# A change to a kernel

A Trainium2 kernel in Tile. Each change is traced through the code before it is run; then its result is given, and at the end why.

## The inputs

From the reference program:

~~~python
D_MODEL = 1024
BATCH = 1
SEQ = 512
DEPTH = 2
CHUNK = 64
Q_BLOCK = 128
HEAD_DIM = 64
N_HEADS_TOTAL = D_MODEL // HEAD_DIM
N_HEADS_B = N_HEADS_TOTAL // 4
N_HEADS_A = (N_HEADS_TOTAL - N_HEADS_B) // 2
N_HEADS_C = N_HEADS_TOTAL - N_HEADS_A - N_HEADS_B
DIFF_QK_DIM = HEAD_DIM // 2
DIFF_V_DIM = HEAD_DIM
WIDTH_A = N_HEADS_A * HEAD_DIM
WIDTH_B = N_HEADS_B * DIFF_V_DIM
WIDTH_C = N_HEADS_C * HEAD_DIM
B_QK_WIDTH = N_HEADS_B * 2 * DIFF_QK_DIM
D_MIX = WIDTH_A + WIDTH_B + WIDTH_C
IN_COLS = 3 * WIDTH_A + 2 * B_QK_WIDTH + WIDTH_B + 3 * WIDTH_C
LEFT_CHUNKS = 8
BAND = (LEFT_CHUNKS + 1) * CHUNK
REL_CLIP = 128
D_FF = 2816
NORM_EPS = 1e-6
NEG_INF = -1e30
FFN_RESIDUAL_WEIGHT = 0.5
N_META = 16
GROUP_HEAD_DIM = 64
D_MIX_2 = D_MODEL
ATTN_HEADS = 8
ATTN_HEAD_DIM = 64
D_ATTN = ATTN_HEADS * ATTN_HEAD_DIM
D_CONV = D_MIX_2 // 4
D_SC = D_MIX_2 - D_ATTN - D_CONV
CONV_KERNEL = 31
SC_KERNEL = 3
FFN_KERNEL = 3
RMS_EPS = 1e-6
LN_EPS = 1e-5
D_IN = sum(IN_SPLITS)
def setup_inputs(seed=0):
    out = dict(first_inputs(seed))
    for name, value in second_inputs(seed + 1).items():
        if name != "x":
            out[name + "_2"] = value
    return out
def setup_inputs(seed=0):
    import zlib
    import numpy as np
    out = dict(_drawn_inputs(seed))
    spreads = {}
    factors = {'diff_lambda_q1': 2.984,
     'diff_lambda_k1': 7.104,
     'a_dw_b_2': 4.28,
     'a_ln_g_2': 2.871,
     'a_ln_b_2': 8.0}
    for name, (base, spread) in spreads.items():
        noise = np.random.default_rng([zlib.crc32(name.encode()), seed]).standard_normal(out[name].shape)
        drawn = base * np.exp(spread * noise) if base else spread * noise
        out[name] = __import__('jax').numpy.asarray(drawn.astype(out[name].dtype))
    for name, factor in factors.items():
        out[name] = (out[name] * factor).astype(out[name].dtype)
    return out
~~~

## The kernel

This version passes the check below. Parts that the changes do not touch are left out, as marked.

~~~python
from contextlib import ExitStack
import math
import concourse.bass as bass
import concourse.tile as tile
from concourse import mybir
from concourse._compat import with_exitstack
F32 = mybir.dt.float32
F32R = mybir.dt.float32r
BF16 = mybir.dt.bfloat16
ACTF = mybir.ActivationFunctionType
ALU = mybir.AluOpType
PSUM = bass.MemoryType.PSUM
D = 1024
KC = 8
DFF = 2816
NFF = 22
T0 = 16
TALL = 528
# ... lines 19 to 22 left out
BIG = 1e30
# ... lines 24 to 40 left out
def block_stack_kernel(ctx: ExitStack, tc: tile.TileContext, x_in, meta_in, vec_in, lam_in, wup1, wdn1, wqk1,
                       wv1, wo1, strip_a, wqk2, wv2, wcv2, wpw2, wo2, wup2, wdn2, c_ident, c_stripb,
                       c_cmask, c_fstrip, c_tri, c_sel, c_selc, out, n_sub=99):
    nc = tc.nc
    act, dve, pe, pool = nc.scalar, nc.vector, nc.tensor, nc.gpsimd
    one = ctx.enter_context(tc.tile_pool(name="one", bufs=1))
    wp = ctx.enter_context(tc.tile_pool(name="wp", bufs=1))
    hp = ctx.enter_context(tc.tile_pool(name="hp", bufs=42))
    sp = ctx.enter_context(tc.tile_pool(name="sp", bufs=6))
    ps = ctx.enter_context(tc.tile_pool(name="ps", bufs=1, space=PSUM))
    def half(dt=F32, name="h"):
        return hp.tile([128, HB], dt, tag="h", name=name)
    small_bufs = {"mn": 8, "ls": 6, "rl": 6, "rt": 6, "rt_s": 4, "lf": 6, "nl": 4}
    def small(shape, name="sm"):
        return sp.tile(shape, F32, tag=name, bufs=small_bufs.get(name, 2), name=name)
    bank_tags = {"acc": 3, "s": 2, "t": 2, "o": 1}
# ... lines 57 to 67 stand in the diff
    identb = one.tile([128, 128], BF16, name="identb")
    cmask = one.tile([128, 128], BF16, name="cmask")
    onec = one.tile([128, 1], F32, name="onec")
    zeroc = one.tile([128, 1], F32, name="zeroc")
    epsc = one.tile([128, 2], F32, name="epsc")
    sel2 = one.tile([128, 2], F32, name="sel2")
    selc = one.tile([128, 8], F32, name="selc")
    lamc = one.tile([128, 2 * DEPTH], F32, name="lamc")
    def V(name, l, i=0, n=1):
        c = VCOL[name, l] + i
        return vec[:, c:c + n]
    def wunit(src, n):
        raw = wp.tile([128, 1056], F32, tag="wr", bufs=2, name="wr")
        nc.sync.dma_start(out=raw[:, :n], in_=src)
        hi = wp.tile([128, 1056], F32R, tag="wh", bufs=4, name="wh")
        act.activation(out=hi[:, :n], in_=raw[:, :n], func=ACTF.Copy)
        lo = wp.tile([128, 1056], F32R, tag="wl", bufs=4, name="wl")
        dve.tensor_tensor(out=lo[:, :n], in0=raw[:, :n], in1=hi[:, :n].bitcast(F32), op=ALU.subtract)
        return hi, lo
    def mm3(o, w, wsl, x, xsl, start, stop):
        wh, wl = w
        xh, xl = x
        pe.matmul(out=o, lhsT=wh[wsl], rhs=xh[xsl], start=start, stop=False)
        pe.matmul(out=o, lhsT=wh[wsl], rhs=xl[xsl], start=False, stop=False)
        pe.matmul(out=o, lhsT=wl[wsl], rhs=xh[xsl], start=False, stop=stop)
# ... lines 93 to 106 left out
    HALF = {b: (Half(0, b), Half(1, b)) for b in (1, 2)}
    def rows_to_rb(h, acc, dest_sbuf, scale, eps_col):
        nb = 3 if h.meta else 2
        st = bank("t")
# ... lines 111 to 114 left out
        sq = small([128, 3], "rt_s")
        act.activation(out=sq[:, :nb], in_=st[:, :nb], func=ACTF.Sqrt, scale=scale,
                       bias=epsc[:, eps_col:eps_col + 1])
        r = small([128, 3], "rt")
        dve.reciprocal(out=r[:, :nb], in_=sq[:, :nb])
# ... lines 120 to 131 left out
        rb = half(name="rb")
# ... lines 133 to 141 left out
    def split_half(opnd, h, g, chunk_hook=None):
        acc = None
        for c in range(KC):
# ... lines 145 to 147 left out
            gs = g(c)
# ... lines 149 to 154 left out
        for c in range(KC):
            xs = xT[:, c, h.g]
            sq = half(name="sq")
            act.activation(out=sq[:, h.c], in_=xs, func=ACTF.Square)
            if acc is None:
                acc = sq
            else:
                dve.tensor_tensor(out=acc[:, h.c], in0=acc[:, h.c], in1=sq[:, h.c], op=ALU.add)
        opnd.r[h.i], opnd.rb[h.i] = rows_to_rb(h, acc, True, 1.0 / D, 0)
# ... lines 164 to 168 left out
    def evac_out(res, h, c, p):
        sq = half(name="sqo")
        act.activation(out=sq[:, h.c], in_=p[:, h.c], func=ACTF.Square)
        f = half(name="f")
        act.activation(out=f[:, h.c], in_=p[:, h.c], func=ACTF.Copy, scale=res.gpost(c))
        res.f[h.i, c] = f
        if h.i not in res.acc:
            res.acc[h.i] = sq
        else:
            a = res.acc[h.i]
            dve.tensor_tensor(out=a[:, h.c], in0=a[:, h.c], in1=sq[:, h.c], op=ALU.add)
    def boundary(res, h, opnd, hn, gnext):
        _, rp = rows_to_rb(h, res.acc[h.i], False, 1.0 / D, 0)
        def upd(c):
            f = res.f[h.i, c]
            dve.tensor_tensor(out=f[:, h.c], in0=f[:, h.c], in1=rp[:, h.c], op=ALU.mult)
            dve.tensor_tensor(out=xT[:, c, h.g], in0=xT[:, c, h.g], in1=f[:, h.c], op=ALU.add)
        if opnd is None:
            for c in range(KC):
                upd(c)
                nc.sync.dma_start(out=out[:, c, h.lo - T0 if h.i else 0:h.hi - T0],
# ... lines 190 to 202 stand in the diff
        hid = {}
        with ExitStack() as st:
            fp = st.enter_context(tc.tile_pool(name="fp", bufs=1))
            def full(dt=F32, name="fz"):
                return fp.tile([128, TALL], dt, tag="fz", bufs=4, name=name)
            def hidden(ft):
                if ft not in hid:
                    hid[ft] = (fp.tile([128, TALL], F32R, tag="hid", bufs=44, name="hh"),
# ... lines 211 to 213 left out
            def evac1(key, h, p):
                ft, is_up = key
# ... lines 216 to 227 left out
            def evac2(key, h, p):
                ft, is_up = key
# ... lines 230 to 251 left out
            evac = evac1 if conv_w is None else evac2
# ... lines 253 to 264 left out
            res = Result(gpost)
# ... lines 266 to 274 left out
            for ft in range(KC - 2):
                pp = [abank(True), abank(True)]
# ... lines 277 to 282 left out
            fa, fb = KC - 2, KC - 1
            ws = {}
# ... lines 285 to 295 left out
            evac_out(res, H[1], fb, p)
            p = abank(True)
            for n, j in enumerate((2, 0, 1)):
                w = ws[fa, 2] if j == 2 else dn_unit(fa, j)
                dn_mm(w, j, H[1], p, n == 0, n == 2)
            evac_out(res, H[1], fa, p)
            boundary(res, H[1], nxt[1], HN[1], nxt[2])
# ... lines 303 to 327 stand in the diff
            sc = scale(key)
            t = half(name="qt")
            dve.tensor_tensor(out=t[:, h.c], in0=p[:, h.c], in1=opnd.rb[h.i][:, h.c], op=ALU.mult)
            act.activation(out=qh[:, h.g], in_=t[:, h.c], func=ACTF.Copy, scale=sc)
            dve.scalar_tensor_tensor(out=ql[:, h.g], in0=t[:, h.c], scalar=sc, in1=qh[:, h.g].bitcast(F32),
                                     op0=ALU.mult, op1=ALU.subtract)
        return evac
    def v_proj(opnd, us, tbs, width, get_v, extra=None):
        for (h, a, b, rcol) in tbs:
# ... lines 337 to 346 left out
            vt = get_v(a)
# ... lines 348 to 356 left out
    def mmqk(o, q, qs, k, ks, p0, kk, extra=None):
# ... lines 358 to 366 left out
    def head_rows(h):
        return slice(64 * (h % 2), 64 * (h % 2) + 64)
    UP, DN = slice(0, 64), slice(64, 128)
    def mixer1(l, opnd, gpost, nxt):
        H = HALF[1]
        li = 0.8 - 0.6 * math.exp(-0.3 * l)
        with ExitStack() as st:
            mp = st.enter_context(tc.tile_pool(name="mp", bufs=1))
            def L(dt=F32R, name="L"):
                return mp.tile([128, TALL], dt, tag="L", bufs=18, name=name)
            def work(name="w"):
                return mp.tile([128, 512], F32, tag="wk", bufs=4, name=name)
            def strip():
                return mp.tile([128, 512], F32, tag="st", bufs=2, name="strip")
            Y = {}
            def ytile(c):
                if c not in Y:
                    Y[c] = (mp.tile([128, TALL], F32R, tag="Y", bufs=16, name="yh"),
                            mp.tile([128, TALL], F32R, tag="Y", bufs=16, name="yl"))
                return Y[c]
            def proj_pair(g):
                dst = {0: (L(name="qh"), L(name="ql")), 1: (L(name="kh"), L(name="kl"))}
                qs = 0.125 if g < 3 else (-(32.0 ** -0.5) if g < 5 else -0.125)
                ev = qk_evac(opnd, dst, lambda key: qs if key == 0 else 1.0)
                for j in range(2):
                    lin_group([(j, wunit(wqk1[l, 2 * g + j], KC * 128))], opnd, H, ev, False)
                return dst
            def proj_first():
                dsts, units = {}, []
                for g in range(2):
                    dsts[g] = {j: (L(name="qh"), L(name="ql")) for j in range(2)}
# ... lines 398 to 404 stand in the diff
                us = [wunit(wv1[l, g, j], 4 * 256) for j in range(2)]
                def get(a):
                    vt[g, (a - T0) // 128] = t = mp.tile([128, 512], F32R, tag="L", bufs=18, name="v")
                    return t
                v_proj(opnd, us, [(h, a, b, j) for h in H for j, (a, b) in enumerate(h.tb)], 256, get)
            def vsl(hv, tb):
                return vt[hv // 4, tb][:, (hv % 4) * 128:(hv % 4) * 128 + 128]
            def transposed(src, n, pt, qb):
                nk = n // 128
                tp = bank("t")
                for kb in range(nk):
                    pe.transpose(tp[:, kb * 128:kb * 128 + 128], src[:, kb * 128:kb * 128 + 128], ident)
                ph, pl = pt
# ... lines 418 to 422 left out
            def new_pt():
                return (mp.tile([128, 4, 256], F32R, tag="pt", bufs=4, name="pth"),
                        mp.tile([128, 4, 256], F32R, tag="pt", bufs=4, name="ptl"))
            def pv(hv, pr, pt):
                o = bank("o")
                nk = 2 * pr + 2
                for kb in range(nk):
                    q0 = 128 if kb == nk - 1 else 0
                    for j in range(2):
                        pe.matmul(out=o[:, q0:256], lhsT=vsl(hv, kb), rhs=pt[j][:, kb, q0:256],
                                  start=kb == 0 and j == 0, stop=kb == nk - 1 and j == 1)
                return o
            def y_out(o, h, c, pr):
                a = head_rows(h)
                yh, yl = ytile(c)
                cs = slice(T0 + 256 * pr, T0 + 256 * pr + 256)
                act.activation(out=yh[a, cs], in_=o[UP, 0:256], func=ACTF.Copy)
                t = half(name="ot")
                dve.tensor_tensor(out=t[UP, 0:256], in0=o[UP, 0:256], in1=yh[a, cs].bitcast(F32), op=ALU.subtract)
                dve.tensor_tensor(out=yl[a, cs], in0=t[UP, 0:256], in1=o[DN, 0:256], op=ALU.add)
# ... lines 443 to 451 stand in the diff
                            s = bank("s")
                            mmqk(s[:, :n], d[0], qcols(qb), d[1], slice(T0, T0 + n), p0, 64,
                                 [(s[:, n - 128:n], identb, cmask)])
                            be = work("be")
                            act.activation(out=be[:, :n], in_=s[:, :n], func=ACTF.Sigmoid)
                            nb = work("nb")
                            act.activation(out=nb[:, :n], in_=s[:, :n], func=ACTF.Sigmoid, scale=-1.0)
# ... lines 459 to 464 left out
            def softmax_part(s, n, stp, sc_out):
                mn = small([128, 1], "mn")
                dve.tensor_tensor_reduce(out=sc_out[:, :n], in0=s[:, :n], in1=stp[:, 512 - n:512], scale=1.0,
                                         scalar=3.0e38, op0=ALU.add, op1=ALU.min, accum_out=mn)
                lsum = small([128, 1], "ls")
                act.activation(out=sc_out[:, :n], in_=sc_out[:, :n], func=ACTF.Exp, scale=-1.0, bias=mn,
                               accum_out=lsum)
# ... lines 472 to 484 stand in the diff
                            s = bank("s")
                            mmqk(s[:, :n], d[0], qcols(qb), d[1], slice(T0, T0 + n), p0, 64)
                            sc = work("sc")
                            rl = softmax_part(s, n, stp, sc)
                            dve.tensor_scalar(out=sc[:, :n], in0=sc[:, :n], scalar1=rl, scalar2=None, op0=ALU.mult)
                            transposed(sc, n, pt, qb)
                        y_out(pv(10 + h, pr, pt), h, g, pr)
            def att_b(g, d, yb):
                for h in (2 * g, 2 * g + 1):
# ... lines 494 to 496 left out
                    for pr in range(2):
                        pt = new_pt()
                        for qb in (2 * pr, 2 * pr + 1):
                            n = 128 * (qb + 1)
                            sc, rl = [], []
# ... lines 502 to 518 left out
            def subln(g, yb):
                sq = work("bsq")
# ... lines 521 to 525 left out
                rs = small([128, 8], "bs")
                act.activation(out=rs, in_=st_[:, 0:8], func=ACTF.Sqrt, scale=1.0 / 64, bias=epsc[:, 0:1])
                r = small([128, 8], "br")
                dve.reciprocal(out=r, in_=rs)
                for hf in range(2):
                    rp = bank("t")
                    for j in range(2):
                        tb = 2 * hf + j
                        R = half(name="bR")
                        dve.tensor_copy(out=R[:, 0:128].rearrange("p (a b) -> p a b", a=2),
                                        in_=r[:, 2 * tb:2 * tb + 2].unsqueeze(2).to_broadcast([128, 2, 64]))
                        pe.transpose(rp[:, j * 128:j * 128 + 128], R[:, 0:128], ident)
                    yh, yl = ytile(3 + g)
                    cs = slice(T0 + 256 * hf, T0 + 256 * hf + 256)
                    t = half(name="bn")
                    dve.scalar_tensor_tensor(out=t[:, 0:256], in0=yb[:, cs], scalar=V("diff_subln_g", l),
                                             in1=rp[:, 0:256], op0=ALU.mult, op1=ALU.mult)
                    act.activation(out=yh[:, cs], in_=t[:, 0:256], func=ACTF.Copy, scale=1.0 - li)
                    dve.scalar_tensor_tensor(out=yl[:, cs], in0=t[:, 0:256], scalar=1.0 - li,
                                             in1=yh[:, cs].bitcast(F32), op0=ALU.mult, op1=ALU.subtract)
            d = {}
            dd = proj_first()
            d[0], d[1] = dd[0], dd[1]
            proj_v(0)
            att_c(0, d[0])
            d[2] = proj_pair(2)
            proj_v(1)
            att_c(1, d[1])
            d[3] = proj_pair(3)
            att_c(2, d[2])
            d[4] = proj_pair(4)
            proj_v(2)
            yb = [None, None]
            for i in range(2):
                yb[i] = mp.tile([128, TALL], F32, tag="L", bufs=18, name="yb")
                att_b(i, d[3 + i], yb[i])
# ... lines 562 to 601 stand in the diff
                tb = 0 if a == 0 else (a - 16) // 128 + 1
                f = small([128, 8], "lf")
                lf[tb] = f
                t = small([128, 8], "lft")
                dve.scalar_tensor_tensor(out=t[:n], in0=p[:n, 256:264], scalar=r, in1=V("b_forget_2", l, 0, 8)[:n],
                                         op0=ALU.mult, op1=ALU.add)
                e = small([128, 8], "lfe")
                act.activation(out=e[:n], in_=t[:n], func=ACTF.Abs)
                act.activation(out=e[:n], in_=e[:n], func=ACTF.Exp, scale=-1.0)
                act.activation(out=e[:n], in_=e[:n], func=ACTF.Ln, bias=1.0)
                dve.scalar_tensor_tensor(out=f[:n], in0=t[:n], scalar=0.0, in1=e[:n], op0=ALU.min, op1=ALU.subtract)
            def proj_v(g):
                w = 264 if g == 0 else 256
# ... lines 615 to 621 stand in the diff
            def vsl(h, tb):
                m = TB[tb][1] - TB[tb][0]
                return vt[h // 4, tb][:m, (h % 4) * 128:(h % 4) * 128 + 128]
            def build_f():
                tri = work("tri")
                nc.sync.dma_start(out=tri, in_=c_tri)
                FA = mp.tile([128, TALL], F32R, tag="F", bufs=2, name="FA")
                FB = mp.tile([128, TALL], F32R, tag="F", bufs=2, name="FB")
# ... lines 630 to 639 left out
                for (c0, c1) in ((0, HB), (HB, TALL)):
# ... lines 641 to 646 left out
                                  start=n == 0, stop=n == len(tbs) - 1)
                    m = c1 - c0
                    act.activation(out=FA[0:8, c0:c1], in_=p[0:8, :m], func=ACTF.Copy)
                    act.activation(out=FB[64:72, c0:c1], in_=p[0:8, :m], func=ACTF.Copy)
                    dve.tensor_tensor(out=FA[32:40, c0:c1], in0=p[0:8, :m], in1=FA[0:8, c0:c1].bitcast(F32),
                                      op=ALU.subtract)
# ... lines 653 to 667 stand in the diff
                        pt = [mp.tile([128, nkb, W], F32R, tag="pt", bufs=4, name="pt") for _ in range(2)]
                        for qb in ((0, 1, 2) if pr == 0 else (3, 4)):
                            a, b = TB[qb]
                            m, n = b - a, b
                            sc = work("sc")
                            segs = [(0, n)] if n <= 512 else [(0, HB), (HB, n)]
# ... lines 674 to 691 left out
                            rl = small([128, 1], "rl")
# ... lines 693 to 697 left out
                            t0 = bank("t") if qb == 4 else None
# ... lines 699 to 701 left out
                            for kb in range(1, qb + 1):
                                pe.transpose(tp[:, (kb - 1) * 128:kb * 128], sc[:m, TB[kb][0]:TB[kb][1]], ident[:m, :m])
                            act.activation(out=pt[0][0:16, 0, q0:q0 + m], in_=tm[0:16, off:off + m], func=ACTF.Copy)
                            dve.tensor_tensor(out=pt[1][0:16, 0, q0:q0 + m], in0=tm[0:16, off:off + m],
                                              in1=pt[0][0:16, 0, q0:q0 + m].bitcast(F32), op=ALU.subtract)
                            if qb:
                                tv = tp[:, :qb * 128].rearrange("p (a b) -> p a b", b=128)
                                po = pt[0][:, 1:qb + 1, q0:q0 + 128]
# ... lines 710 to 715 stand in the diff
                            q0 = max(TB[kb][0] - g0, 0)
                            for j in range(2):
                                pe.matmul(out=o[:, q0:W], lhsT=vsl(h, kb), rhs=pt[j][:km, kb, q0:W],
# ... lines 719 to 746 stand in the diff
                        pe.matmul(out=mu[:, :h.n], lhsT=onesm[:, 0:128], rhs=ys[j][:, h.g], start=j == 0, stop=j == 1)
                    for j in range(2):
                        dve.tensor_tensor(out=ys[j][:, h.g], in0=ys[j][:, h.g], in1=mu[:, :h.n], op=ALU.subtract)
                    acc = half(name="lacc")
                    act.activation(out=acc[:, h.c], in_=ys[0][:, h.g], func=ACTF.Square)
                    sq = half(name="lsq")
                    act.activation(out=sq[:, h.c], in_=ys[1][:, h.g], func=ACTF.Square)
                    dve.tensor_tensor(out=acc[:, h.c], in0=acc[:, h.c], in1=sq[:, h.c], op=ALU.add)
                    _, rp = rows_to_rb(h, acc, False, 1.0 / 256, 1)
# ... lines 756 to 758 left out
                for j in range(2):
                    act.activation(out=ys[j], in_=ys[j], func=ACTF.Silu, scale=V("a_ln_g_2", l, j),
                                   bias=V("a_ln_b_2", l, j))
                    ah, al = L(name="ah"), L(name="al")
                    act.activation(out=ah, in_=ys[j], func=ACTF.Copy)
                    dve.tensor_tensor(out=al, in0=ys[j], in1=ah.bitcast(F32), op=ALU.subtract)
                    ops.append((ah, al))
                w = wunit(wpw2[l], 512)
                for ft in range(2):
                    for h in H:
                        p = bank("acc")
                        for c in range(2):
# ... lines 771 to 845 stand in the diff
            h = HALF[1][i]
            nc.sync.dma_start(out=xT[:, c, h.g], in_=x_in[:, c, h.lo - T0:h.hi - T0])
    nc.sync.dma_start(out=ident, in_=c_ident)
    nc.sync.dma_start(out=xT[:, :, 0:T0], in_=meta_in)
    nc.sync.dma_start(out=selc, in_=c_selc[:, 0:8])
    nc.sync.dma_start(out=sel2, in_=c_selc[:, 8:10])
# ... lines 852 to 861 left out
    for l in range(DEPTH):
# ... lines 863 to 866 left out
        pr = small([128, 64], "lamp")
# ... lines 868 to 887 left out
    opnd = Operand()
# ... lines 889 to 891 left out
    for i, (kind, l) in enumerate(subs):
        if i + 1 < len(subs):
            k2, l2 = subs[i + 1]
            nopnd = Operand()
            nxt = (HALF[blk_of(k2)], nopnd, lambda c, k2=k2, l2=l2: V(pre[k2], l2, c))
        else:
            nopnd = None
            nxt = (HALF[blk_of(kind)], None, None)
# ... lines 900 to 910 left out
        opnd = nopnd
# ... lines 912 to 951 left out
    qk, wv, wo, stp = [], [], [], []
# ... lines 953 to 970 left out
        rb = np.concatenate([g["rel_bias"][l], np.full((6, 1), -BIG, f32)], 1)
        stp.append(rb[:, idx])
    a["wqk1"], a["wv1"], a["wo1"], a["strip_a"] = map(np.stack, (qk, wv, wo, stp))
    qk, wv, cvu, pw, wo, up, dn = [], [], [], [], [], [], []
# ... lines 975 to 999 left out
    selc = np.zeros((128, 10), f32)
# ... lines 1001 to 1008 left out
def kernel(**inputs):
# ... lines 1010 to 1017 left out
    for name in _INS:
        a = laid[name]
        arrays[f"in_{name}_dram"] = a
        args.append(nc.dram_tensor(f"in_{name}_dram", a.shape, _mybir.dt.from_np(a.dtype), kind="ExternalInput").ap())
    args.append(nc.dram_tensor("out_0_dram", (128, 8, 512), _mybir.dt.float32, kind="ExternalOutput").ap())
# ... lines 1023 to 1027 left out
~~~

## The check

Each version is built for the chip and then run in the instruction-level simulator with its race detector on. The run must end, and the outputs must be finite and agree with the reference within bounds. A version can fail by a data race, a semaphore race, a deadlock, NaN or inf, wrong values, a read of memory that it has not written, or a refusal by the build. The simulator fills memory that was never written with NaN and refuses most reads of bytes that still belong to an earlier tile. Tile gives a tile its slot at its first write; tiles of one tag take their slots in the order in which the code first writes them, while other ready work may be reordered; a deadlock over slots is found when the kernel is built. The race detector takes semaphore waits and drains, with what follows from them, as order. Queue order serves between TensorE's matmuls and transposes, except in the row-tile case below; on another engine it does not order a compute instruction's write after an earlier compute instruction's read, whatever the distance. It also counts as data races, when nothing orders them, two engines on one PSUM bank and 32-partition quadrant, reads included; two matmuls from different row tiles of one tiling mode into one bank and quadrant; and two Pool instructions in which different Q7 cores both read or both write the same 16 partitions, the cores being counted from each operand's start partition. A wait on an engine's compute instruction covers its earlier compute instructions. Most reads of SBUF or PSUM bytes last written under another tensor's name are refused, padding included.

## Change 1, to the kernel above

~~~diff
--- before.py
+++ after.py
@@ -57,11 +57,11 @@
     def bank(tag, shape=(128, 512)):
         return ps.tile(list(shape), F32, tag=tag, bufs=bank_tags[tag], name="ps_" + tag)
     rot = [0]
-    def abank(ffn):
-        if not ffn:
+    def abank(wide):
+        if not wide:
             return bank("acc")
-        rot[0] = (rot[0] + 1) % 5
-        return bank(("acc", "s", "acc", "s", "acc")[rot[0]])
+        rot[0] = (rot[0] + 1) % 6
+        return bank(("acc", "s", "acc", "o", "acc", "s")[rot[0]])
     xT = one.tile([128, KC, TALL], F32, name="xT")
     vec = one.tile([128, NV], F32, name="vec")
     ident = one.tile([128, 128], F32, name="ident")
@@ -190,13 +190,14 @@
                                   in_=xT[:, c, max(h.lo, T0):h.hi])
         else:
             split_half(opnd, hn, gnext, upd)
-    def lin_group(units, opnd, halves, evac, ffn):
+    def lin_group(units, opnd, halves, evac, wide):
         for h in halves:
-            for key, w in units:
-                p = abank(ffn)
-                for c in range(KC):
+            pp = [abank(wide) for _ in units]
+            for c in range(KC):
+                for (key, w), p in zip(units, pp):
                     mm3(p[:, h.c], w, (slice(None), slice(c * 128, c * 128 + 128)), opnd.at(h.i, c),
                         (slice(None), h.c), c == 0, c == KC - 1)
+            for (key, w), p in zip(units, pp):
                 evac(key, h, p)
     def ffn(blk, wup, wdn, opnd, gpost, nxt, conv_w=None):
         H = HALF[blk]
@@ -303,25 +304,20 @@
     def out_proj(blk, wo, ysrc, gpost, nxt):
         H = HALF[blk]
         res = Result(gpost)
-        for ft in range(KC - 4):
-            w = wunit(wo[ft], KC * 128)
+        for f0 in (0, 4):
+            ws = {ft: wunit(wo[ft], KC * 128) for ft in range(f0, f0 + 4)}
             for h in H:
-                p = bank("acc")
-                for c in range(KC):
-                    y, sl = ysrc(c, h)
-                    mm3(p[:, h.c], w, (slice(None), slice(c * 128, c * 128 + 128)), y, (slice(None), sl),
-                        c == 0, c == KC - 1)
-                evac_out(res, h, ft, p)
-        ws = {ft: wunit(wo[ft], KC * 128) for ft in range(KC - 4, KC)}
-        for h in H:
-            for ft in range(KC - 4, KC):
-                p = bank("acc")
-                for c in range(KC):
-                    y, sl = ysrc(c, h)
-                    mm3(p[:, h.c], ws[ft], (slice(None), slice(c * 128, c * 128 + 128)), y, (slice(None), sl),
-                        c == 0, c == KC - 1)
-                evac_out(res, h, ft, p)
-            boundary(res, h, nxt[1], nxt[0][h.i], nxt[2])
+                for ft in range(f0, f0 + 4):
+                    p = bank("acc")
+                    for c in range(KC):
+                        y, sl = ysrc(c, h)
+                        mm3(p[:, h.c], ws[ft], (slice(None), slice(c * 128, c * 128 + 128)), y, (slice(None), sl),
+                            c == 0, c == KC - 1)
+                    evac_out(res, h, ft, p)
+                if f0:
+                    boundary(res, h, nxt[1], nxt[0][h.i], nxt[2])
+                elif h.i == 0:
+                    yield
     def qk_evac(opnd, dst, scale):
         def evac(key, h, p):
             qh, ql = dst[key]
@@ -398,7 +394,7 @@
                     units += [((g, j), wunit(wqk1[l, 2 * g + j], KC * 128)) for j in range(2)]
                 flat = {(g, j): dsts[g][j] for g in range(2) for j in range(2)}
                 ev = qk_evac(opnd, flat, lambda key: 0.125 if key[1] == 0 else 1.0)
-                lin_group(units, opnd, H, ev, False)
+                lin_group(units, opnd, H, ev, True)
                 return dsts
             vt = {}
             def proj_v(g):
@@ -443,9 +439,9 @@
             def qcols(qb):
                 return slice(T0 + 128 * qb, T0 + 128 * qb + 128)
             def att_c(g, d):
-                for h in (2 * g, 2 * g + 1):
-                    p0 = 64 * (h % 2)
-                    for pr in range(2):
+                for pr in range(2):
+                    for h in (2 * g, 2 * g + 1):
+                        p0 = 64 * (h % 2)
                         pt = new_pt()
                         for qb in (2 * pr, 2 * pr + 1):
                             n = 128 * (qb + 1)
@@ -472,13 +468,13 @@
                 rl = small([128, 1], "rl")
                 dve.reciprocal(out=rl, in_=lsum)
                 return rl
-            def att_a(g, d):
+            def att_a(g, d, prs):
                 for h in (2 * g, 2 * g + 1):
                     p0 = 64 * (h % 2)
                     stp = strip()
                     nc.sync.dma_start(out=stp, in_=strip_a[l, h])
                     pool.tensor_scalar(out=stp, in0=stp, scalar1=-1.0, scalar2=None, op0=ALU.mult)
-                    for pr in range(2):
+                    for pr in prs:
                         pt = new_pt()
                         for qb in (2 * pr, 2 * pr + 1):
                             n = 128 * (qb + 1)
@@ -562,40 +558,56 @@
                 d[5 + i] = proj_pair(5 + i)
                 subln(i, yb[i])
             proj_v(3)
-            att_a(0, d[5])
+            att_a(0, d[5], (0,))
             d[7] = proj_pair(7)
-            att_a(1, d[6])
-            att_a(2, d[7])
-            out_proj(1, wo1[l], lambda c, h: (Y[c], h.g), gpost, nxt)
+            att_a(1, d[6], (0,))
+            att_a(2, d[7], (0,))
+            op = out_proj(1, wo1[l], lambda c, h: (Y[c], h.g), gpost, nxt)
+            for i in range(3):
+                att_a(i, d[5 + i], (1,))
+                if i == 0:
+                    next(op)
+            for _ in op:
+                pass
     def mixer2(l, opnd, gpost, nxt):
         H = HALF[2]
         TB = [(0, 16), (16, 144), (144, 272), (272, 400), (400, 528)]
         with ExitStack() as st:
             mp = st.enter_context(tc.tile_pool(name="mq", bufs=1))
             def L(dt=F32R, name="L"):
-                return mp.tile([128, TALL], dt, tag="L", bufs=18, name=name)
+                return mp.tile([128, TALL], dt, tag="L", bufs=26, name=name)
             def work(name="w"):
                 return mp.tile([128, TALL], F32, tag="wk", bufs=3, name=name)
             def cv(name="cv"):
-                return mp.tile([128, TALL], F32, tag="cv", bufs=5, name=name)
-            Y = {c: mp.tile([128, TALL], F32, tag="Y", bufs=8, name="y") for c in range(KC)}
+                return mp.tile([128, TALL], F32, tag="cv", bufs=4, name=name)
+            Yt = {}
+            def Y(c):
+                if c not in Yt:
+                    Yt[c] = L(F32, "y")
+                return Yt[c]
             fstrip = mp.tile([128, TALL], F32, tag="fs", bufs=1, name="fstrip")
             nc.sync.dma_start(out=fstrip, in_=c_fstrip)
             def proj(units, ev, grouped=False):
                 if grouped:
-                    lin_group([(k, wunit(s, KC * 128)) for k, s in units], opnd, H, ev, False)
+                    lin_group([(k, wunit(s, KC * 128)) for k, s in units], opnd, H, ev, True)
                 else:
                     for k, s in units:
                         lin_group([(k, wunit(s, KC * 128))], opnd, H, ev, False)
             dq = {}
-            def proj_pairs(gs, grouped):
+            def proj_pairs(gs, grouped, more=(), more_ev=None):
                 flat = {}
                 for g in gs:
                     dq[g] = {j: (L(name="qh"), L(name="ql")) for j in range(2)}
                     for j in range(2):
                         flat[g, j] = dq[g][j]
-                ev = qk_evac(opnd, flat, lambda key: -0.125 if key[1] == 0 else 1.0)
-                proj([((g, j), wqk2[l, 2 * g + j]) for g in gs for j in range(2)], ev, grouped)
+                qk = qk_evac(opnd, flat, lambda key: -0.125 if key[1] == 0 else 1.0)
+                def ev(key, h, p):
+                    if key[0] == "m":
+                        more_ev(key[1], h, p)
+                    else:
+                        qk(key, h, p)
+                proj([((g, j), wqk2[l, 2 * g + j]) for g in gs for j in range(2)] +
+                     [(("m", k), s) for k, s in more], ev, grouped)
             vt = {}
             lf = {}
             def forget(a, n, p, r):
@@ -615,7 +627,7 @@
                 us = [wunit(wv2[l, g, j, :, 0:4 * w], 4 * w) for j in range(2)]
                 def get(a):
                     tb = 0 if a == 0 else (a - 16) // 128 + 1
-                    vt[g, tb] = t = mp.tile([128, 512], F32R, tag="L", bufs=18, name="v")
+                    vt[g, tb] = t = mp.tile([128, 512], F32R, tag="L", bufs=26, name="v")
                     return t
                 tbs = [(H[0], 0, 16, 2)] + [(h, a, b, j) for h in H for j, (a, b) in enumerate(h.tb)]
                 v_proj(opnd, us, tbs, w, get, forget if g == 0 else None)
@@ -653,15 +665,18 @@
                     dve.tensor_tensor(out=FB[96:104, c0:c1], in0=p[0:8, :m], in1=FA[0:8, c0:c1].bitcast(F32),
                                       op=ALU.subtract)
                 return FA, FB
-            def att(g, FA, FB):
+            def att(g, prs=(0, 1), fill=lambda: None):
                 d = dq[g]
-                for h in (2 * g, 2 * g + 1):
-                    p0 = 64 * (h % 2)
-                    fbh = mp.tile([128, TALL], F32R, tag="fbh", bufs=1, name="fbh")
-                    dve.tensor_scalar(out=fbh, in0=FB.bitcast(F32), scalar1=selc[:, h:h + 1], scalar2=None,
-                                      op0=ALU.mult)
-                    a_ = head_rows(h)
-                    for pr in range(2):
+                fb = {}
+                for pr in prs:
+                    for h in (2 * g, 2 * g + 1):
+                        p0 = 64 * (h % 2)
+                        if h not in fb:
+                            fb[h] = mp.tile([128, TALL], F32R, tag="fbh", bufs=2, name="fbh")
+                            dve.tensor_scalar(out=fb[h], in0=FB.bitcast(F32), scalar1=selc[:, h:h + 1], scalar2=None,
+                                              op0=ALU.mult)
+                        fbh = fb[h]
+                        a_ = head_rows(h)
                         g0 = 0 if pr == 0 else HB
                         W = HB if pr == 0 else 256
                         nkb = 3 if pr == 0 else 5
@@ -710,6 +725,7 @@
                                 act.activation(out=po, in_=tv, func=ACTF.Copy)
                                 dve.tensor_tensor(out=pt[1][:, 1:qb + 1, q0:q0 + 128], in0=tv, in1=po.bitcast(F32),
                                                   op=ALU.subtract)
+                                fill()
                         o = bank("o")
                         for kb in range(nkb):
                             km = TB[kb][1] - TB[kb][0]
@@ -719,28 +735,34 @@
                                           start=kb == 0 and j == 0, stop=kb == nkb - 1 and j == 1)
                         t = half(name="ot")
                         act.activation(out=t[UP, 0:W], in_=o[DN, 0:W], func=ACTF.Copy)
-                        dve.tensor_tensor(out=Y[g][a_, g0:g0 + W], in0=t[UP, 0:W], in1=o[UP, 0:W], op=ALU.add)
+                        dve.tensor_tensor(out=Y(g)[a_, g0:g0 + W], in0=t[UP, 0:W], in1=o[UP, 0:W], op=ALU.add)
             def plain(dst):
                 def ev(key, h, p):
                     dve.tensor_tensor(out=dst[key][:, h.g], in0=p[:, h.c], in1=opnd.rb[h.i][:, h.c], op=ALU.mult)
                 return ev
-            def conv_branch():
-                ys = []
-                for j in range(2):
-                    t = {0: cv("av"), 1: cv("ag")}
-                    proj([(0, wcv2[l, j]), (1, wcv2[l, 2 + j])], plain(t))
-                    act.activation(out=t[1], in_=t[1], func=ACTF.Sigmoid)
-                    dve.tensor_tensor(out=t[0], in0=t[0], in1=t[1], op=ALU.mult)
-                    y = cv("cy")
-                    w = V("a_dw_w_2", l, 31 * j, 31)
-                    dve.tensor_scalar(out=y, in0=t[0], scalar1=w[:, 30:31], scalar2=V("a_dw_b_2", l, j),
-                                      op0=ALU.mult, op1=ALU.add)
-                    for s in range(1, 31):
-                        dve.scalar_tensor_tensor(out=y[:, s:], in0=t[0][:, :TALL - s], scalar=w[:, 30 - s:31 - s],
-                                                 in1=y[:, s:], op0=ALU.mult, op1=ALU.add)
-                    ys.append(y)
+            ca = {}
+            def conv_in(j):
+                ca[j] = {0: cv("av"), 1: cv("ag")}
+                return [((0, j), wcv2[l, j]), ((1, j), wcv2[l, 2 + j])]
+            def conv_ev(key, h, p):
+                i, j = key
+                dve.tensor_tensor(out=ca[j][i][:, h.g], in0=p[:, h.c], in1=opnd.rb[h.i][:, h.c], op=ALU.mult)
+            def conv_taps(j):
+                t = ca[j]
+                act.activation(out=t[1], in_=t[1], func=ACTF.Sigmoid)
+                dve.tensor_tensor(out=t[0], in0=t[0], in1=t[1], op=ALU.mult)
+                y = Y(4 + j)
+                w = V("a_dw_w_2", l, 31 * j, 31)
+                dve.tensor_scalar(out=y, in0=t[0], scalar1=w[:, 30:31], scalar2=V("a_dw_b_2", l, j),
+                                  op0=ALU.mult, op1=ALU.add)
+                for s in range(1, 31):
+                    dve.scalar_tensor_tensor(out=y[:, s:], in0=t[0][:, :TALL - s], scalar=w[:, 30 - s:31 - s],
+                                             in1=y[:, s:], op0=ALU.mult, op1=ALU.add)
+                    yield
+            def conv_tail():
                 onesm = half(name="onesm")
                 pool.memset(onesm[:, 0:128], 1.0 / 256)
+                ys = [Y(4), Y(5)]
                 for h in H:
                     mu = bank("t")
                     for j in range(2):
@@ -771,75 +793,99 @@
                             k = (ft * 2 + c) * 128
                             mm3(p[:, :h.n], w, (slice(None), slice(k, k + 128)), ops[c], (slice(None), h.g),
                                 c == 0, c == 1)
-                        act.activation(out=Y[4 + ft][:, h.g], in_=p[:, :h.n], func=ACTF.Copy)
-            def sc_branch():
-                for j in range(2):
-                    t = {0: Y[6 + j], 1: cv("scc"), 2: cv("scx")}
-                    proj([(i, wcv2[l, 4 + 2 * i + j]) for i in range(3)], plain(t))
-                    dve.tensor_tensor(out=t[1], in0=t[1], in1=t[2], op=ALU.mult)
-                    w = V("sc_conv_w_2", l, 3 * j, 3)
-                    y = cv("scy")
-                    act.activation(out=y, in_=t[1], func=ACTF.Copy, scale=w[:, 2:3])
-                    for s in (1, 2):
-                        dve.scalar_tensor_tensor(out=y[:, s:], in0=t[1][:, :TALL - s], scalar=w[:, 2 - s:3 - s],
-                                                 in1=y[:, s:], op0=ALU.mult, op1=ALU.add)
-                    dve.tensor_tensor(out=Y[6 + j], in0=Y[6 + j], in1=y, op=ALU.mult)
-            def head_norm():
-                sel = mp.tile([16, 1024], F32R, tag="pt", bufs=4, name="sel")
-                pool.dma_start(out=sel, in_=c_sel)
-                out_ = {}
-                for h in H:
-                    blocks = h.tb + ([(0, 128)] if h.meta else [])
-                    nb = len(blocks)
-                    stt = bank("t")
-                    for c in range(KC):
-                        sq = half(name="hsq")
-                        act.activation(out=sq[:, h.c], in_=Y[c][:, h.g], func=ACTF.Square)
-                        for j, (a, b) in enumerate(blocks):
-                            pe.matmul(out=stt[:, 16 * j + 2 * c:16 * j + 2 * c + 2], lhsT=sq[:, a - h.g0:b - h.g0],
-                                      rhs=sel2, start=True, stop=True)
-                    rs = small([128, 48], "hs")
-                    act.activation(out=rs[:, :16 * nb], in_=stt[:, :16 * nb], func=ACTF.Sqrt, scale=1.0 / 64,
-                                   bias=epsc[:, 0:1])
-                    r = small([128, 48], "hr")
-                    dve.reciprocal(out=r[:, :16 * nb], in_=rs[:, :16 * nb])
-                    rt = bank("t")
-                    for j, (a, b) in enumerate(h.tb):
-                        pe.transpose(rt[0:16, a - h.g0:b - h.g0], r[:, 16 * j:16 * j + 16], ident)
-                    if h.meta:
-                        pe.transpose(rt[0:16, 0:16], r[0:16, 32:48], ident[0:16, 0:16])
-                    rh, rl = half(F32R, "rh"), half(F32R, "rl")
-                    act.activation(out=rh[0:16, h.c], in_=rt[0:16, h.c], func=ACTF.Copy)
-                    dve.tensor_tensor(out=rl[0:16, h.c], in0=rt[0:16, h.c], in1=rh[0:16, h.c].bitcast(F32),
-                                      op=ALU.subtract)
-                    for c in range(KC):
-                        rb = bank("s")
-                        for j, x in enumerate((rh, rl)):
-                            pe.matmul(out=rb[:, h.c], lhsT=sel[:, c * 128:c * 128 + 128], rhs=x[0:16, h.c],
-                                      start=j == 0, stop=j == 1)
-                        dve.scalar_tensor_tensor(out=Y[c][:, h.g], in0=Y[c][:, h.g], scalar=V("head_g_2", l, c),
-                                                 in1=rb[:, h.c], op0=ALU.mult, op1=ALU.mult)
-                        if c not in out_:
-                            out_[c] = (L(name="yh"), L(name="yl"))
-                        yh, yl = out_[c]
-                        act.activation(out=yh[:, h.g], in_=Y[c][:, h.g], func=ACTF.Copy)
-                        dve.tensor_tensor(out=yl[:, h.g], in0=Y[c][:, h.g], in1=yh[:, h.g].bitcast(F32),
-                                          op=ALU.subtract)
-                return out_
-            proj_pairs([0, 1], True)
+                        act.activation(out=Y(4 + ft)[:, h.g], in_=p[:, :h.n], func=ACTF.Copy)
+            def sc_branch(j):
+                t = {0: Y(6 + j), 1: cv("scc"), 2: cv("scx")}
+                proj([(i, wcv2[l, 4 + 2 * i + j]) for i in range(3)], plain(t))
+                dve.tensor_tensor(out=t[1], in0=t[1], in1=t[2], op=ALU.mult)
+                w = V("sc_conv_w_2", l, 3 * j, 3)
+                y = cv("scy")
+                act.activation(out=y, in_=t[1], func=ACTF.Copy, scale=w[:, 2:3])
+                for s in (1, 2):
+                    dve.scalar_tensor_tensor(out=y[:, s:], in0=t[1][:, :TALL - s], scalar=w[:, 2 - s:3 - s],
+                                             in1=y[:, s:], op0=ALU.mult, op1=ALU.add)
+                dve.tensor_tensor(out=t[0], in0=t[0], in1=y, op=ALU.mult)
+            yo, sel = {}, []
+            def head_norm(cs, h):
+                while 2 * len(sel) < len(cs):
+                    t = half(F32R, "sel")
+                    pool.dma_start(out=t[0:16, 0:256], in_=c_sel[:, 256 * len(sel):256 * len(sel) + 256])
+                    sel.append(t)
+                blocks = h.tb + ([(0, 128)] if h.meta else [])
+                nb, m = len(blocks), 2 * len(cs)
+                stt = bank("t")
+                for i, c in enumerate(cs):
+                    sq = half(name="hsq")
+                    act.activation(out=sq[:, h.c], in_=Y(c)[:, h.g], func=ACTF.Square)
+                    for j, (a, b) in enumerate(blocks):
+                        pe.matmul(out=stt[:, m * j + 2 * i:m * j + 2 * i + 2], lhsT=sq[:, a - h.g0:b - h.g0],
+                                  rhs=sel2, start=True, stop=True)
+                rs = small([128, 48], "hs")
+                act.activation(out=rs[:, :m * nb], in_=stt[:, :m * nb], func=ACTF.Sqrt, scale=1.0 / 64,
+                               bias=epsc[:, 0:1])
+                r = small([128, 48], "hr")
+                dve.reciprocal(out=r[:, :m * nb], in_=rs[:, :m * nb])
+                rt = bank("t")
+                for j, (a, b) in enumerate(h.tb):
+                    pe.transpose(rt[0:m, a - h.g0:b - h.g0], r[:, m * j:m * j + m], ident)
+                if h.meta:
+                    pe.transpose(rt[0:m, 0:16], r[0:16, 2 * m:3 * m], ident[0:16, 0:16])
+                rh, rl = half(F32R, "rh"), half(F32R, "rl")
+                act.activation(out=rh[0:m, h.c], in_=rt[0:m, h.c], func=ACTF.Copy)
+                dve.tensor_tensor(out=rl[0:m, h.c], in0=rt[0:m, h.c], in1=rh[0:m, h.c].bitcast(F32), op=ALU.subtract)
+                for i, c in enumerate(cs):
+                    rb = bank("s")
+                    for j, x in enumerate((rh, rl)):
+                        pe.matmul(out=rb[:, h.c], lhsT=sel[i // 2][0:m, i % 2 * 128:i % 2 * 128 + 128], rhs=x[0:m, h.c],
+                                  start=j == 0, stop=j == 1)
+                    y = Y(c)
+                    dve.scalar_tensor_tensor(out=y[:, h.g], in0=y[:, h.g], scalar=V("head_g_2", l, c),
+                                             in1=rb[:, h.c], op0=ALU.mult, op1=ALU.mult)
+                    if c not in yo:
+                        yo[c] = (L(name="yh"), L(name="yl"))
+                    yh, yl = yo[c]
+                    act.activation(out=yh[:, h.g], in_=y[:, h.g], func=ACTF.Copy)
+                    dve.tensor_tensor(out=yl[:, h.g], in0=y[:, h.g], in1=yh[:, h.g].bitcast(F32), op=ALU.subtract)
+            def taps_filler(gens, per):
+                def fill():
+                    for _ in range(per):
+                        while gens:
+                            try:
+                                next(gens[0])
+                                break
+                            except StopIteration:
+                                gens.pop(0)
+                return fill
+            proj_pairs([0], True, conv_in(0), conv_ev)
             proj_v(0)
             FA, FB = build_f()
-            att(0, FA, FB)
+            proj_pairs([1], False)
+            t0 = [conv_taps(0)]
+            fill = taps_filler(t0, 2)
+            att(0, fill=fill)
+            proj(conv_in(1), conv_ev)
             proj_pairs([2], False)
-            att(1, FA, FB)
+            t0.append(conv_taps(1))
+            att(1, fill=fill)
+            proj_v(1)
             proj_pairs([3], False)
-            proj_v(1)
-            conv_branch()
-            att(2, FA, FB)
-            sc_branch()
-            att(3, FA, FB)
-            yo = head_norm()
-            out_proj(2, wo2[l], lambda c, h: (yo[c], h.g), gpost, nxt)
+            att(2, (0,), fill=fill)
+            sc_branch(0)
+            att(2, (1,), fill=fill)
+            while t0:
+                fill()
+            sc_branch(1)
+            conv_tail()
+            att(3, (0,))
+            for h in H:
+                head_norm([0, 1, 2, 6, 7, 4, 5], h)
+            head_norm([3], H[0])
+            op = out_proj(2, wo2[l], lambda c, h: (yo[c], h.g), gpost, nxt)
+            att(3, (1,))
+            next(op)
+            head_norm([3], H[1])
+            for _ in op:
+                pass
     nc.sync.dma_start(out=vec, in_=vec_in)
     for i in range(2):
         for c in range(KC):
~~~

### Trace

1. Inventory, in diff order.
 - `abank`: the rotation goes from 5 to 6 entries and now includes tag "o" (1 buffer).
 - `lin_group`: one bank per unit is taken up front, and the c loop is outermost.
 - `out_proj`: becomes a generator with two batches of four units (wh/wl, 4 buffers each) and a `yield` after H[0] of batch 0.
 - `proj_first`: wide banks.
 - `att_c`: pr is now outside h.
 - `att_a`: takes `prs`; `pool.tensor_scalar` on the strip is unchanged.
 - mixer1 tail: three `att_a` calls with (0,), then three with (1,), with `next(op)` after the first of those.
 - mixer2: tag "L" 18→26, "cv" 5→4, "Y" tag removed and its tiles taken from "L", "fbh" 1→2.
 - `att`: pr is outside h, with `fill()`. The convolution is split into `conv_in`, `conv_ev`, `conv_taps`, `conv_tail`; `sc_branch(j)` and `head_norm(cs, h)` are new forms, and the order at the end is new.

2. Can `lin_group` hold more banks than exist? `rot` is raised first, so the picks run "s", "acc", "o", "acc", "s", "acc" for indices 1 to 5, then 0. Any four consecutive picks use at most 2 "s", 2 or 3 "acc" and 1 "o". `proj_first` has 4 units, and `proj_pairs([0], True, conv_in(0), conv_ev)` has 2 + 2 = 4. The tag counts 3, 2 and 1 cover that. Interleaved accumulation groups sit in separate tiles; the Trainium skill's page on PSUM limits a `first_mm` clear to one bank and the quadrants written, so no group clears another's bits. No conflict here.

3. Are four weight units enough for the c-outer order? wh and wl have 4 buffers each and the four units are written before the loop. In `out_proj`, batch 0 takes four, and batch 4 takes its own only after H[1] of batch 0 is emitted. No `wunit` call sits in `att_a` between the yield and the resumption. This closes.

4. Does H[0] of the suspended projection read unwritten Y? In block 1, pr 0 writes `slice(T0, T0 + 256)`, columns 16 to 272, and W = HB beside 256 of 528 gives HB = 272. All three `att_a(…, (0,))` calls precede `next(op)`, so Y[0..2] have columns 16:272. Y[3] and Y[4] come from `subln`, and `att_c` finished earlier. The Half class is left out; the input loads `h.lo - T0` agree with a lower end of 16. Resumption follows the last `att_a(2, …, (1,))`.

5. `att_c` with pr outside: each `new_pt()` pair is consumed by its own `pv` before the next, so pt (4 buffers) still holds two pairs. `strip()` is reloaded at each `att_a` call; 2 buffers serve one head at a time.

6. Which "L" tiles (18 buffers in mixer1) are live at `d[7] = proj_pair(7)`? A pair has qh, ql, kh, kl: 4 tiles. `proj_v(g)` makes one tile per 128-token block: 512/128 = 4. `vsl(hv, tb)` reads `vt[hv // 4, tb]`, and `att_a` passes `10 + h`.
 - Old code, up to `proj_v(3)`: d5, d6, vt[2], vt[3] = 16. `att_a(0, d[5])` then runs both pr values; heads 10 and 11 are the last readers of d5 and vt[2], which leaves 8, and d7 brings it to 12.
 - New code: `att_a(0, d[5], (0,))` reads d5 and vt[2], but `att_a(0, d[5], (1,))` reads both again later. For pr 1, `nk = 2 * pr + 2` = 4, so all four vt[2] blocks are read, and `mmqk` takes q and k of d5. Nothing is released: 4 + 4 + 4 + 4 = 16.
 - d7 asks for 4 more: 20 against 18.

7. Does another tile expire in time to save it? The yb tiles, also tag "L", last to `subln`, already over. vt[1] ended with `att_b(0)` (heads 6 and 7). d6 is read by `att_a(1, …)` in both rounds, and vt[3] by heads 12 to 15 in both. The two free slots go to d7's qh and ql. kh and kl need a slot that only the end of `att_a(0, d[5], (1,))` can free.

8. Could the scheduler run that later work ahead, since it does not read d7? It needs tiles of "pt", "wk", "st" and bank "s". Tiles of one tag are first written in code order. `att_a(2, d[7], (0,))` is coded before `att_a(0, d[5], (1,))` and takes tiles of each of those tags. Its bank "s" tile is first written by `mmqk(…, d[1], …)`, which reads d7's kh and kl. So kh waits for d5's release, d5's release waits for the later "s" tile, that tile's first write comes after the earlier "s" tile's, and the earlier one waits for kh. The cycle closes on every schedule.

9. mixer2, counting "L" (26). Before `head_norm`, d3 (4) and vt[1, *] (5 blocks, TB has five) wait for `att(3, (1,))`, and Y(0) to Y(7) are all live: 17. The ah/al tiles of `conv_tail` are gone. `head_norm([0, 1, 2, 6, 7, 4, 5], H[0])` creates `yo[c]` pairs for seven chunks: 14 tiles. Each Y(c) in that list is read again for H[1], so none is freed: 31 against 26. The fifth pair already fails: 17 + 8 = 25, its yh is the 26th, and its yl finds nothing. The H[1] pass cannot overtake, since its bank "s" and bank "t" tiles follow those of H[0]. A second, independent shortage.

10. Other new parts of mixer2. `cv`: av, ag of j = 0 are live until the taps end, and j = 1 adds two, making 4 of 4. `sc_branch(0)` then asks for scc, scx, scy while the j = 1 taps may still be pending; j = 0's pair is used up by its 30 steps at 2 per fill, and scy would be a third new tile. How far the fills have advanced is countable: `if qb:` gives 4 fills per head, 8 per `att` of both prs and so 16 steps, hence j = 0 ends in `att(1)`. After its two are free, scc and scx fit beside av/ag of j = 1, but scy does not until j = 1's taps end, after `att(2, (1,))`. That is a third shortage of the same kind. The sel operand has rows 0:m and starts at partition 0 like `x[0:m]`, which is legal.

11. Space: in mixer2, 26 L replaces 18 L + 8 Y of equal size, and one cv is traded for one fbh, so growth is nil and no refusal for room arises from it.

12. Weighing. The bank rotation, weight units and Y columns close. The slot cycle on tag "L" at `proj_pair(7)` is certain and met in the first mixer1, before mixer2's shortages, while the build is placing tiles and before any value is computed. The forecast is a deadlock over slots, found at build.

Verdict before the run: it deadlocks (chance of passing: 3 in 100).

### Result

The version deadlocked.

~~~text
DeadlockException: Deadlock detected!
Tile kh_7393 (needed by I-7492, InstActivation from kernel.py::327) is waiting for a slot of tag 'L' of pool 'mp' (bufs=18); all of that tag's slots are held by kh_6534, kh_7006, kl_6535, kl_7007, qh_6532, qh_7004, qh_7391, ql_6533, ql_7005, ql_7392, v_6140, v_6168, v_6196, v_6224, v_7208, v_7236, v_7264, v_7292.
Tile wh_8309 (needed by I-8310, InstActivation from kernel.py::83) is waiting for a slot of tag 'wh' (without tag= or offset=, a tile's tag is its name) of pool 'wp' (bufs=4); all of that tag's slots are held by wh_7827, wh_7833, wh_7839, wh_7845.
Tile ps_acc_7938 (needed by I-7939, InstMatmult from kernel.py::90) is waiting for a slot of tag 'acc' of pool 'ps' (bufs=3); all of that tag's slots are held by ps_acc_7849, ps_acc_7878, ps_acc_7908.
Tile strip_7715 (needed by I-7716, InstDMACopy from kernel.py::475) is waiting for a slot of tag 'st' of pool 'mp' (bufs=2); all of that tag's slots are held by strip_7619, strip_7668.
Tile wr_8319 (needed by I-8320, InstDMACopy from kernel.py::81) is waiting for a slot of tag 'wr' (without tag= or offset=, a tile's tag is its name) of pool 'wp' (bufs=2); all of that tag's slots are held by wr_8307, wr_8313.
If the tiles on a line above must be live at the same time, raise bufs= for their tag or give some of them another tag.
  line 1069, in kernel: with _tile.TileContext(nc) as tc:
~~~

## Trying a fix

Step 6 found this: `kh_7393` of d7 waits on tag 'L' (18), held by d5, d6, eight v tiles and d7's own q pair. Group 0 must finish both rounds before `proj_pair(7)`. Step 9's `head_norm` shortage, 31 against 26, is the same slip; smaller chunk groups mend it.

~~~diff
--- before.py
+++ after.py
@@ -559,12 +559,12 @@
                 subln(i, yb[i])
             proj_v(3)
-            att_a(0, d[5], (0,))
+            att_a(0, d[5], (0, 1))
             d[7] = proj_pair(7)
             att_a(1, d[6], (0,))
             att_a(2, d[7], (0,))
             op = out_proj(1, wo1[l], lambda c, h: (Y[c], h.g), gpost, nxt)
-            for i in range(3):
+            for i in (1, 2):
                 att_a(i, d[5 + i], (1,))
-                if i == 0:
+                if i == 1:
                     next(op)
             for _ in op:
@@ -878,6 +878,7 @@
             conv_tail()
             att(3, (0,))
-            for h in H:
-                head_norm([0, 1, 2, 6, 7, 4, 5], h)
+            for cs in ([0, 1, 2], [6, 7, 4], [5]):
+                for h in H:
+                    head_norm(cs, h)
             head_norm([3], H[0])
             op = out_proj(2, wo2[l], lambda c, h: (yo[c], h.g), gpost, nxt)
~~~

In mixer1 d5 and vt[2] end before d7, so 8 + 4 = 12 of 18. In mixer2 the groups peak at 23, 26 and 25, and chunk 3 at 26 of 26, with no slack. Step 10's `cv` shortage does not arise: ag of j = 1 ends at the first tap step, in `att(1)`, leaving 1 + 3 = 4. No buffer is added. Left-out lines that hold another "L" tile are the remaining risk. Chance of passing: 83 in 100.

The patched version passed the check.

The patched version passed, though not on a chip. The patch cures the slot cycle. It takes back part of the change: group 0 is no longer split, and after `next(op)` only group 2's second round remains, not those of groups 1 and 2. "must finish" is too strong, since more slots, if they fit, would serve too. "the same slip" is false: step 9's 31 can drain, so the `head_norm` hunk looks unneeded.

## Why change 1 failed

The rule comes from the message and the check: a tag with all slots held gives none until the last use of a holder is ordered, and tiles of one tag are first written in code order. Before the change, `att_a(0, d[5])` ran both rounds ahead of `d[7] = proj_pair(7)`, so no later code read d[5] or `vt[2]` and their eight slots came free in time.

On a chip. The build stops while the instructions are being ordered, so no program exists and nothing reaches a chip.

The trace in hindsight. Steps 6 to 8 decided it: 20 against 18, as the holder list confirms. Step 8 closed the cycle through bank "s"; the message prints "st", a tag that step 8 had also named.

Step 2: "2 or 3 "acc"" is wrong; any four consecutive picks hold exactly 2.

Step 5: "2 buffers serve one head at a time" does not fit the message, which shows two strips held, and the code takes one strip per head.

Step 9: the count in code order is right, but "cannot overtake" is false. Each `rb` bank is freed by the scaling of `y`, without `yo`, so by the printed lines `att(3, (1,))` can run and free 9 slots. The demand then ends at 8 + 16 = 24 of 26. The patched version also avoids that wait, so its run does not test this.

Step 10: "live until the taps end" fails for ag, last read by the multiply into `t[0]`; av plus three sc tiles is 4 of 4. The patched version leaves those lines as they were and passed.

Step 7's heads for `vt[1]` and step 4's Half rest on left-out lines.

To carry over. When a change moves a tile's last use behind a later allocation of the same tag, recount the tag with that tile still held, then ask whether the moved work can overtake. An earlier tile of a tag that it needs blocks it if that tile's first write depends on the missing slot, and can block it if only its release does; an operand that waits for the slot blocks it too.
